# A change to a kernel

A Trainium2 kernel in Tile. Each change is traced through the code before it is run; then its result is given, and at the end why.

## The inputs

From the reference program:

~~~python
D_MODEL = 1024
BATCH = 1
SEQ = 256
DEPTH = 1
POOL_WIDTH = D_MODEL // 2
POOL_WINDOWS = (2, 4, 8, 16)
POOL_GROUPS = len(POOL_WINDOWS)
POOL_GROUP_DIM = POOL_WIDTH // POOL_GROUPS
HEAD_DIM = 64
ATTN_WIDTH = D_MODEL - POOL_WIDTH
ATTN_HEADS = ATTN_WIDTH // HEAD_DIM
MIX_WIDTH = POOL_WIDTH + ATTN_WIDTH
MOBA_BLOCK = 256
MOBA_TOPK = 3
Q_CHUNK = 128
ROPE_THETA = 10000.0
MEM_LEN = 256
XATTN_HEADS = 4
XATTN_HEAD_DIM = D_MODEL // XATTN_HEADS
D_FF = 2816
CONV_WIDTH = 3
EPS = 1e-6
kernel_name = 'hybrid_pool_moba_xattn_convffn'
_drawn_inputs = setup_inputs
def setup_inputs(seed: int = 0) -> dict:
    key = jax.random.key(seed)
    ks = jax.random.split(key, 24)
    f32 = jnp.float32
    def nrm(k, shape, scale):
        return jax.random.normal(k, shape, f32) * scale
    def gain(k, shape):
        return 1.0 + 0.1 * jax.random.normal(k, shape, f32)
    L = DEPTH
    return {
        'x': jax.random.normal(ks[0], (BATCH, SEQ, D_MODEL), f32),
        'mem': jax.random.normal(ks[1], (BATCH, MEM_LEN, D_MODEL), f32),
        'norm_mix_g': gain(ks[2], (L, D_MODEL)),
        'w_in': nrm(ks[3], (L, D_MODEL, POOL_WIDTH + 3 * ATTN_WIDTH), D_MODEL ** -0.5),
        'pool_w': nrm(ks[4], (L, POOL_GROUPS, POOL_GROUP_DIM, POOL_GROUP_DIM), POOL_GROUP_DIM ** -0.5),
        'pool_scale': gain(ks[5], (L, POOL_WIDTH)),
        'q_norm_g': gain(ks[6], (L, HEAD_DIM)),
        'k_norm_g': gain(ks[7], (L, HEAD_DIM)),
        'w_out': nrm(ks[8], (L, MIX_WIDTH, D_MODEL), MIX_WIDTH ** -0.5),
        'norm_xattn_g': gain(ks[9], (L, D_MODEL)),
        'norm_mem_g': gain(ks[10], (L, D_MODEL)),
        'w_xq': nrm(ks[11], (L, D_MODEL, D_MODEL), D_MODEL ** -0.5),
        'w_xkv': nrm(ks[12], (L, D_MODEL, 2 * D_MODEL), D_MODEL ** -0.5),
        'xq_norm_g': gain(ks[13], (L, XATTN_HEAD_DIM)),
        'xk_norm_g': gain(ks[14], (L, XATTN_HEAD_DIM)),
        'w_xo': nrm(ks[15], (L, D_MODEL, D_MODEL), D_MODEL ** -0.5),
        'norm_ffn_g': gain(ks[16], (L, D_MODEL)),
        'w_up': nrm(ks[17], (L, D_MODEL, 2 * D_FF), D_MODEL ** -0.5),
        'conv_w': nrm(ks[18], (L, CONV_WIDTH, 2 * D_FF), CONV_WIDTH ** -0.5),
        'conv_b': nrm(ks[19], (L, 2 * D_FF), 0.01),
        'w_down': nrm(ks[20], (L, D_FF, D_MODEL), D_FF ** -0.5),
    }
def setup_inputs(seed=0):
    import zlib
    import numpy as np
    out = dict(_drawn_inputs(seed))
    spreads = {}
    factors = {'q_norm_g': 4.457,
     'k_norm_g': 4.672,
     'norm_xattn_g': 5.819,
     'norm_mem_g': 4.079,
     'xq_norm_g': 5.522,
     'xk_norm_g': 5.912,
     'conv_b': 28.457,
     'norm_ffn_g': 2.77}
    for name, (base, spread) in spreads.items():
        noise = np.random.default_rng([zlib.crc32(name.encode()), seed]).standard_normal(out[name].shape)
        drawn = base * np.exp(spread * noise) if base else spread * noise
        out[name] = __import__('jax').numpy.asarray(drawn.astype(out[name].dtype))
    for name, factor in factors.items():
        out[name] = (out[name] * factor).astype(out[name].dtype)
    return out
~~~

## The kernel

This version passes the check below.

~~~python
from contextlib import ExitStack
import numpy as np
import concourse.bass as bass
import concourse.tile as tile
from concourse import mybir
from concourse._compat import with_exitstack
F32 = mybir.dt.float32
F32R = mybir.dt.float32r
I32 = mybir.dt.int32
AF = mybir.ActivationFunctionType
ALU = mybir.AluOpType
AX = mybir.AxisListType
P = 128
D = 1024
S = 256
KT = D // P
TT = S // P
DFF = 2816
NFF = DFF // P
HEADS = 8
HD = 64
XH = 4
XD = 256
WINDOWS = (2, 4, 8, 16)
EPS = 1e-6
UNIT = 1024
NEG = -float(2.0 ** 100)
LOOK = 4
LOOKS = [4, 4, 4, 4, 2, 3, 4, 2, 4, 4, 4, 1]
HOLD = [3, 1, 0]
RAW = 3
MISC = 8
FIRST = 4
WAIT_MEAN = [0]
WAIT_STAT = [2, 14, 8, 0, 0, 30]
WAIT_ROPE = [6, 6, 0]
WAIT_QK = [12, 14, 11, 25, 0, 2]
WAIT_V = [2, 10]
WAIT_MEM = [2, 2]
WAIT_SCORE = [5, 4, 0, 9, 1, 6]
WAIT_ATTN = [2, 6, 0]
WAIT_POOL = [1, 6, 0, 7, 1, 5, 2, 2, 1]
WAIT_KEY = [0, 8, 7, 2, 0, 13, 5]
WAIT_R1 = [6]
WAIT_X = [3, 0, 0, 0, 10, 0, 6, 13, 8]
WAIT_VALUE = [32]
WAIT_R2 = [6, 6, 1, 0, 1]
WAIT_LOW = [2]
WAIT_UP = [6, 4, 5, 7, 9, 8]
WAIT_LAST = [0, 1, 2, 1, 2, 1]
N_LAST = 3
SCALED = 3
WARM = 8
C_GMIX, C_X = 0, KT
FIRST_X = [0] + [C_X + k * S for k in (1, 2, 4, 8)]
FIRST_W = [0, 512, 1024, 1536, 2048]
C_GMEM, C_GX, C_GFFN = (C_X + KT * S + 8 * i for i in range(3))
C_GXQ = C_GFFN + KT
C_GXK, C_PS = C_GXQ + 2, C_GXQ + 4
C_CW = C_PS + 4
C_CB = C_CW + 3 * 2 * NFF
C_SCAL = C_CB + 2 * NFF
T_ID, T_MASK = 0, 128
T_COS, T_SIN = 384, 512
T_GQ, T_GQS, T_GK, T_GKS = 640, 704, 768, 832
T_CNT = 896
T_COLS = 960
@with_exitstack
def block_kernel(ctx: ExitStack, tc: tile.TileContext, wpack: bass.AP, xpack: bass.AP, scal: bass.AP,
                 memT: bass.AP, table: bass.AP, out: bass.AP):
    nc = tc.nc
    pe, act, dve, pool = nc.tensor, nc.scalar, nc.vector, nc.gpsimd
    const = ctx.enter_context(tc.tile_pool(name="const", bufs=1))
    wring = ctx.enter_context(tc.tile_pool(name="wring", bufs=1))
    pairs = ctx.enter_context(tc.tile_pool(name="pairs", bufs=4))
    temps = ctx.enter_context(tc.tile_pool(name="temps", bufs=1))
    small = ctx.enter_context(tc.tile_pool(name="small", bufs=1))
    psum = ctx.enter_context(tc.tile_pool(name="psum", bufs=1, space=bass.MemoryType.PSUM))
    ctx.enter_context(tc.manual_schedule())
    turn = [0]
    def bank():
        turn[0] += 1
        return psum.tile([P, 512], F32, name=f"bank{turn[0]}", tag="bank", bufs=8)
    def t2(name, dtype=F32):
        return temps.tile([P, 512], dtype, name=name, tag="t2", bufs=19)
    def t1(name):
        return temps.tile([P, S], F32, name=name, tag="t1", bufs=8)
    def pair(name, cols=KT * S):
        return pairs.tile([P, 2 * cols], F32R, name=name, tag="pair", bufs=4)
    def sm(name, n, dtype=F32):
        return small.tile([P, n], dtype, name=name)
    jobs = []
    def go(gen):
        job = [gen, True]
        jobs.append(job)
        step(job)
        return job
    def step(job):
        if next(job[0], jobs) is jobs:
            job[1] = False
    def tick():
        for job in list(jobs):
            if job[1]:
                step(job)
            if not job[1]:
                jobs.remove(job)
    def finish(*which):
        while any(job[1] for job in which):
            tick()
    def wait(n):
        for _ in range(n):
            yield
    def after(*which):
        while any(job[1] for job in which):
            yield
    sc = const.tile([P, C_SCAL], F32, name="sc")
    resid = sc[:, C_X:C_X + KT * S].rearrange("p (k s) -> p k s", k=KT)
    tab = const.tile([P, T_COLS], F32, name="tab")
    raw = {}
    split = {}
    n_units = wpack.shape[0] * 2
    next_load = [0]
    next_split = [0]
    look = [LOOKS[0]]
    def block(flat, lo, hi):
        return flat[P * lo:P * hi].rearrange("(p n) -> p n", p=P)
    def load_chunk(c, cuts=(0, 2 * UNIT), queue=nc.sync):
        raw[c] = wring.tile([P, 2 * UNIT], F32, name=f"raw{c}", tag="raw", bufs=RAW)
        for lo, hi in zip(cuts, cuts[1:]):
            load_part(c, lo, hi, queue)
        next_load[0] = c + 1
    def load_part(c, lo, hi, queue=nc.sync):
        src = wpack[c, :, lo:hi]
        if c == 0:
            src = block(wpack[c].rearrange("p n -> (p n)"), lo, hi)
        queue.dma_start(raw[c][:, lo:hi], src)
    def loads_to(c):
        while next_load[0] <= min(c, n_units // 2 - 1):
            load_chunk(next_load[0])
            if next_load[0] in side_loads:
                side_loads[next_load[0]]()
    misc = {}
    maskr = const.tile([P, 6 * P], F32R, name="maskr")
    maskr6 = maskr.rearrange("p (a s) -> p a s", a=6)
    def unit(u):
        c, i = divmod(u, 2)
        return raw[c][:, i * UNIT:(i + 1) * UNIT]
    def split_h(u, r=slice(0, UNIT), copy=act.copy):
        if u // 2 == MISC:
            for j in range(2 * (u % 2), 2 * (u % 2) + 2):
                misc[j] = maskr[:, 2 * P:] if j == 2 else t2(f"misc{j}", F32R)
                act.copy(misc[j], unit(u)[:, 512 * (j % 2):512 * (j % 2) + 512])
            return
        if u not in split:
            split[u] = [wring.tile([P, UNIT], F32R, name=f"wh{u}", tag="wh", bufs=LOOK + 3), None]
        copy(split[u][0][:, r], unit(u)[:, r])
    def split_l(u, r=slice(0, UNIT)):
        if u // 2 == MISC:
            if u % 2 == 1:
                misc["l"] = t2("misc_l", F32R)
                dve.tensor_tensor(misc["l"], unit(u)[:, 512:], misc[3].bitcast(F32), op=ALU.subtract)
            return
        if split[u][1] is None:
            split[u][1] = wring.tile([P, UNIT], F32R, name=f"wl{u}", tag="wl", bufs=LOOK + 2)
        h, l = split[u]
        dve.tensor_tensor(l[:, r], unit(u)[:, r], h[:, r].bitcast(F32), op=ALU.subtract)
    def need(u):
        while next_split[0] <= min(u + look[0] + 1, n_units):
            v = next_split[0]
            if v < n_units:
                loads_to(v // 2 + RAW - 1)
                split_h(v)
            if v > FIRST:
                split_l(v - 1)
            next_split[0] += 1
        return split.get(u)
    cnt = [0]
    def rsqrt(x, n, quick=False):
        cnt[0] += 1
        y, t = sm(f"rs{cnt[0]}y", n), sm(f"rs{cnt[0]}t", n)
        dve.tensor_scalar(y.bitcast(I32), x.bitcast(I32), -0.5, float(0x5F3759DF), op0=ALU.mult, op1=ALU.add)
        for _ in range(3):
            if quick:
                dve.tensor_tensor(t, y, y, op=ALU.mult)
                dve.scalar_tensor_tensor(t, t, -0.5, x, op0=ALU.mult, op1=ALU.mult)
                dve.scalar_tensor_tensor(y, t, 1.5, y, op0=ALU.add, op1=ALU.mult)
                continue
            pool.tensor_tensor(t, y, y, op=ALU.mult)
            pool.tensor_tensor(t, t, x, op=ALU.mult)
            pool.tensor_scalar(t, t, -0.5, 1.5, op0=ALU.mult, op1=ALU.add)
            pool.tensor_tensor(y, t, y, op=ALU.mult)
        return y
    def head_scale(name, ss, n, width, small_eps):
        x = sm(name, TT * n)
        for tt in range(TT):
            c = slice(tt * n, (tt + 1) * n)
            dve.tensor_scalar(x[:, c], ss[:, c], 1.0 / width, col(small_eps, tt), op0=ALU.mult, op1=ALU.add)
        return rsqrt(x, TT * n)
    def part_h(h, src, scale=None):
        if scale is None:
            act.copy(h, src)
        else:
            act.activation(h, src, AF.Copy, scale=scale)
    def part_l(l, src, h, scale=None):
        if scale is None:
            dve.tensor_tensor(l, src, h.bitcast(F32), op=ALU.subtract)
        else:
            dve.scalar_tensor_tensor(l, src, scale, h.bitcast(F32), op0=ALU.mult, op1=ALU.subtract)
    def evac_split(h, l, src, scale=None):
        part_h(h, src, scale)
        part_l(l, src, h, scale)
    def three(o, stat, mov, start, stop):
        pe.matmul(o, stat[0], mov[0], start=start, stop=False)
        pe.matmul(o, stat[0], mov[1], start=False, stop=False)
        pe.matmul(o, stat[1], mov[0], start=False, stop=stop)
    def halves_of(t):
        return [t[:, 0:S], t[:, S:]]
    def both(b, stat, mov, start, stop):
        n = mov.shape[1] // 2
        if start:
            pe.matmul(b, stat[0], mov, start=True, stop=False)
            pe.matmul(b[:, 0:n], stat[1], mov[:, 0:n], start=False, stop=False)
        else:
            pe.matmul(b[:, 0:n], stat[1], mov[:, 0:n], start=False, stop=False)
            pe.matmul(b, stat[0], mov, start=False, stop=stop)
    def col(t, c):
        return t[:, c:c + 1]
    def tiles(t, *dims):
        names = " ".join("abc"[:len(dims) - 1])
        sizes = dict(zip("abc", dims[:-1]))
        v = t.rearrange(f"p ({names} z s) -> p z {names} s", z=2, **sizes)
        return v[:, 0], v[:, 1], t.rearrange(f"p ({names} w) -> p {names} w", **sizes)
    rows = {}
    def row_mean(acc, name):
        b = bank()
        for tt in range(TT):
            pe.matmul(b[:, tt:tt + 1], acc[:, tt * P:(tt + 1) * P], ones, start=True, stop=True)
        yield from wait(WAIT_MEAN[0])
        v = sm("v" + name, TT)
        dve.tensor_scalar(v, b[:, 0:TT], 1.0 / D, EPS, op0=ALU.mult, op1=ALU.add)
        return v
    def times_eps(v, name):
        e = sm("e" + name, TT)
        pool.tensor_scalar(e, v, EPS, None, op0=ALU.mult)
        return e
    def row_stat(name, src, behind=None):
        yield from wait(WAIT_STAT[3 if name == "x" else 4])
        acc = t1("acc" + name)
        for k in range(KT):
            if k == 0:
                act.activation(acc, src(k), AF.Square)
            else:
                sq = t1(f"sq{name}{k}")
                act.activation(sq, src(k), AF.Square)
                pool.tensor_tensor(acc, sq, acc, op=ALU.add)
            yield from wait(WAIT_STAT[0])
        if behind:
            behind()
        yield from wait(WAIT_STAT[1])
        v = yield from row_mean(acc, name)
        rows["e" + name] = times_eps(v, name)
        yield from wait(WAIT_STAT[2 if name == "x" else 5])
        rows[name] = rsqrt(v, TT)
    def load_mem():
        rows["mT"] = [t2(f"mraw{i}") for i in range(4)]
        for i in range(4):
            nc.sync.dma_start(rows["mT"][i], memT[:, 512 * i:512 * (i + 1)])
    def mem_tile(k):
        return rows["mT"][k // 2][:, (k % 2) * S:(k % 2 + 1) * S]
    side_loads = {5: load_mem}
    def load_x(lo, hi):
        r = slice(C_X + lo * S if lo else 0, C_X + hi * S)
        nc.sync.dma_start(sc[:, r], block(xpack, r.start, r.stop))
    ones = const.tile([P, 1], F32, name="ones")
    dve.memset(ones, 1.0)
    idle = const.tile([P, P], F32, name="idle")
    dve.memset(idle, 0.0)
    warm = bank()
    for _ in range(WARM):
        pe.matmul(warm[:, 0:P], idle, idle, start=True, stop=True)
    load_x(0, 1)
    load_chunk(0, (0, 512), nc.scalar)
    load_part(0, 512, 1024, nc.scalar)
    load_x(1, 2)
    load_part(0, 1024, 1536)
    load_x(2, 4)
    load_part(0, 1536, 2048)
    load_x(4, 8)
    load_chunk(1, (0, 1024, 2048))
    load_chunk(2, (0, 1024, 2048))
    nc.sync.dma_start(tab, table)
    nc.sync.dma_start(sc[:, C_GMEM:], scal)
    xgv = tiles(pair("xg"), KT, S)
    def first_splits():
        for k in range(KT):
            r = slice(k % 2 * 512, k % 2 * 512 + 512)
            part_h(xgv[0][:, k], resid[:, k], col(sc, C_GMIX + k))
            split_h(k // 2, r, dve.tensor_copy if k == 0 else act.copy)
            part_l(xgv[1][:, k], resid[:, k], xgv[0][:, k], col(sc, C_GMIX + k))
            split_l(k // 2, r)
        next_split[0] = FIRST
    first_splits()
    def a_chunk(u0, actv, bk):
        for k in range(KT):
            w = need(u0 + k // 2)
            wv = [t[:, (k % 2) * 512:(k % 2) * 512 + 512] for t in w]
            a = [[t[:, k, tt * P:(tt + 1) * P] for t in actv[:2]] for tt in range(TT)]
            for tt in range(TT):
                pe.matmul(bk[tt], a[tt][0], wv[0], start=k == 0, stop=False)
            for tt in range(TT):
                pe.matmul(bk[tt], a[tt][1], wv[0], start=False, stop=False)
            tick()
            for tt in range(TT):
                pe.matmul(bk[tt], a[tt][0], wv[1], start=False, stop=k == KT - 1)
            tick()
    ident = tab[:, T_ID:T_ID + P]
    identr = const.tile([P, P], F32R, name="identr")
    rope_t = {}
    ggx = sm("ggx", 2)
    def rope_table(n, g, gs):
        t = const.tile([P, 2, TT, HD], F32, name="rope" + n)
        for j, (c, gg) in enumerate(((T_COS, g), (T_SIN, gs))):
            pool.tensor_tensor(t[:, j], tab[:, c:c + 2 * HD].rearrange("p (t d) -> p t d", t=TT),
                               tab[:, None, gg:gg + HD].to_broadcast([P, TT, HD]), op=ALU.mult)
        rope_t[n] = t
    def late_constants():
        act.copy(identr, ident)
        act.copy(maskr[:, 0:2 * P], tab[:, T_MASK:T_MASK + 2 * P])
        pool.tensor_tensor(ggx, sc[:, C_GXQ:C_GXQ + 2], sc[:, C_GXK:C_GXK + 2], op=ALU.mult)
    ssq = {n: sm("ss" + n, TT * HEADS) for n in "qk"}
    roped = {}
    qkT = {}
    sp, sneg = sm("sp", TT * HEADS), sm("sneg", TT * HEADS)
    def rope(n, tt, b):
        m1, m2, sq = t2(f"m1{n}{tt}"), t2(f"m2{n}{tt}"), t2(f"sq{n}{tt}")
        b4 = b.rearrange("p (h g d) -> p h g d", h=HEADS, g=2)
        m24 = m2.rearrange("p (h g d) -> p h g d", h=HEADS, g=2)
        tv = rope_t[n][:, 1, tt].rearrange("p (g d) -> p g d", g=2)
        t1b = rope_t[n][:, 0, tt][:, None, :].to_broadcast([P, HEADS, HD])
        act.activation(sq, b, AF.Square)
        dve.tensor_tensor(m1.rearrange("p (h d) -> p h d", h=HEADS), b.rearrange("p (h d) -> p h d", h=HEADS),
                          t1b, op=ALU.mult)
        yield
        for g in range(2):
            dve.tensor_tensor(m24[:, :, g], b4[:, :, 1 - g],
                              tv[:, g][:, None, :].to_broadcast([P, HEADS, HD // 2]), op=ALU.mult)
        yield
        dve.tensor_reduce(ssq[n][:, tt * HEADS:(tt + 1) * HEADS], sq.rearrange("p (h d) -> p h d", h=HEADS),
                          axis=AX.X, op=ALU.add)
        dve.tensor_tensor(m1, m1, m2, op=ALU.add)
        roped[n, tt] = m1
        yield
    def qk_job(n, bks):
        halves = [rope(n, tt, bks[tt]) for tt in range(TT)]
        for stage in range(3):
            for half in halves:
                next(half)
            yield from wait(WAIT_ROPE[stage])
        while "ex" not in rows:
            yield
        s = head_scale("h" + n, ssq[n], HEADS, HD, rows["ex"])
        if n == "q":
            pool.tensor_scalar(sp, s, HD ** -0.5, None, op0=ALU.mult)
            pool.tensor_scalar(sneg, s, -(HD ** -0.5), None, op0=ALU.mult)
        else:
            yield from wait(WAIT_QK[2])
            for tt in range(TT):
                sv = s[:, tt * HEADS:(tt + 1) * HEADS]
                kr = roped["k", tt].rearrange("p (h d) -> p h d", h=HEADS)
                dve.tensor_tensor(kr, kr, sv[:, :, None].to_broadcast([P, HEADS, HD]), op=ALU.mult)
        yield from wait(WAIT_QK[0 if n == "q" else 1])
        qkT[n] = qk[:, j_of[n] * 4 * S:(j_of[n] + 1) * 4 * S].rearrange("p (j s) -> p j s", j=4)
        bts = []
        for tt in range(TT):
            b = bank()
            for j in range(4):
                pe.transpose(b[:, j * P:(j + 1) * P], roped[n, tt][:, j * P:(j + 1) * P], ident)
            bts.append(b.rearrange("p (j s) -> p j s", j=4))
        yield from wait(WAIT_QK[4])
        for tt in range(TT):
            act.copy(qkT[n][:, :, tt * P:(tt + 1) * P], bts[tt])
        yield from wait(WAIT_QK[5])
    qk = pairs.tile([P, KT * S], F32, name="qkT", tag="pair", bufs=4)
    j_of = {"q": 0, "k": 1}
    def stat_job():
        def tables():
            rope_table("k", T_GK, T_GKS)
            rope_table("q", T_GQ, T_GQS)
        yield from row_stat("x", lambda k: resid[:, k], tables)
        late_constants()
    stat_x = go(stat_job())
    bk = [bank(), bank()]
    a_chunk(0, xgv, bk)
    job_k = go(qk_job("k", bk))
    bq = [bank(), bank()]
    look[0] = LOOKS[1]
    a_chunk(4, xgv, bq)
    job_q = go(qk_job("q", bq))
    bv = [bank(), bank()]
    look[0] = LOOKS[2]
    a_chunk(8, xgv, bv)
    vself = [t2(f"v{tt}") for tt in range(TT)]
    def v_job():
        yield from wait(WAIT_V[1])
        for tt in range(TT):
            act.activation(vself[tt], bv[tt], AF.Copy, scale=col(rows["x"], tt))
            yield from wait(WAIT_V[0])
    mgv = None
    def mem_job():
        yield from wait(WAIT_MEM[1])
        for k in range(KT):
            r = mem_tile(k)
            part_h(mgv[0][:, k], r, col(sc, C_GMEM + k))
            yield from wait(WAIT_MEM[0])
            part_l(mgv[1][:, k], r, mgv[0][:, k], col(sc, C_GMEM + k))
    mgv = tiles(pair("mg"), KT, S)
    job_v = go(v_job())
    job_m = go(mem_job())
    stat_m = go(row_stat("m", mem_tile))
    sums, recs, mxs, nbs = (sm(n, TT * HEADS) for n in ("sums", "recs", "mxs", "nbs"))
    pt0 = {}
    pt1 = {}
    def scores(tt, h0):
        n = 4 if tt == 0 else 2
        w = 512 // n
        bs = [bank().rearrange("p (h k) -> p h k", h=n) for _ in range(2)]
        def product(i, r, **flags):
            for j in range(2):
                h = h0 + 2 * i + j
                d = slice(HD * j, HD * (j + 1))
                pe.matmul(bs[j][:, i, r], qkT["q"][d, h // 2, tt * P:(tt + 1) * P], qkT["k"][d, h // 2, r], **flags)
        for b in bs:
            pe.matmul(b[:, :, w - P:], identr, maskr[:, None, P:2 * P].to_broadcast([P, n, P]), start=True, stop=False,
                      skip_group_check=tt == 1)
        if tt == 1:
            for i in range(n):
                product(i, slice(0, P), start=False, stop=False, skip_group_check=True)
        for i in range(n):
            product(i, slice(w - P, w), start=False, stop=i == n - 1, skip_group_check=tt == 1)
        return bs
    def score_job(tt, h0, bb):
        n = 4 if tt == 0 else 2
        yield from wait(WAIT_SCORE[0])
        c = slice(tt * HEADS + h0, tt * HEADS + h0 + 2 * n - 1, 2)
        dve.tensor_reduce(mxs[:, c], bb, axis=AX.X, op=ALU.max)
        dve.tensor_tensor(nbs[:, c], mxs[:, c], sneg[:, c], op=ALU.mult)
        yield from wait(WAIT_SCORE[1])
        p = t2(f"p{tt}{h0}")
        pv = p.rearrange("p (h k) -> p h k", h=n)
        for j in range(n):
            cc = tt * HEADS + h0 + 2 * j
            act.activation(pv[:, j], bb[:, j], AF.Exp, bias=col(nbs, cc), scale=col(sp, cc), accum_out=col(sums, cc))
        yield from wait(WAIT_SCORE[2])
        dve.reciprocal(recs[:, c], sums[:, c])
        for j in range(n):
            dve.tensor_scalar(pv[:, j], pv[:, j], col(recs, tt * HEADS + h0 + 2 * j), None, op0=ALU.mult)
        yield from wait(WAIT_SCORE[3])
        b = bank()
        for j in range(n):
            for ks in range(tt + 1):
                i = j * (tt + 1) + ks
                pe.transpose(b[:, i * P:(i + 1) * P], pv[:, j, ks * P:(ks + 1) * P], ident)
        yield from wait(WAIT_SCORE[4])
        if tt == 0:
            bb = b.rearrange("p (a h q) -> p a h q", a=2, h=2)
            for a in range(2):
                pt0[h0, a] = t2(f"pt0_{h0}{a}")
                act.copy(pt0[h0, a].rearrange("p (h q) -> p h q", h=2)[:, :, 0:P], bb[:, a])
        else:
            bb = b.rearrange("p (h k q) -> p h k q", h=2, k=2)
            act.copy(pt0[h0 % 2, h0 // 4].rearrange("p (h q) -> p h q", h=2)[:, :, P:], bb[:, :, 0])
            if h0 < 4:
                pt1[h0] = t2(f"pt1_{h0}")
            act.copy(pt1[h0 % 2].rearrange("p (h q) -> p h q", h=4)[:, h0 // 4 * 2:h0 // 4 * 2 + 2], bb[:, :, 1])
        yield from wait(WAIT_SCORE[5])
    cat = []
    def attn_job():
        yield from after(job_q, job_k)
        js = []
        for tt, h0 in ((0, 0), (1, 0), (1, 4)):
            bs = scores(tt, h0)
            for i in range(2):
                js.append(go(score_job(tt, h0 + i, bs[i])))
                yield from wait(WAIT_ATTN[i])
        yield from after(job_v, *js)
        for j in range(4):
            b = bank()
            for part in range(3):
                for i in range(2):
                    h = 2 * j + i
                    o = b[HD * i:HD * (i + 1), 0:S]
                    v = [t[:, h * HD:(h + 1) * HD] for t in vself]
                    p0 = pt0[i, j // 2][:, j % 2 * S:(j % 2 + 1) * S]
                    if part == 0:
                        pe.matmul(o[:, :P], v[0], p0[:, :P], start=True, stop=True)
                    elif part == 1:
                        pe.matmul(o[:, P:], v[0], p0[:, P:], start=True, stop=False)
                    else:
                        pe.matmul(o[:, P:], v[1], pt1[i][:, j * P:(j + 1) * P], start=False, stop=True)
            yield from wait(WAIT_ATTN[2])
            evac_split(cat[0][:, 4 + j], cat[1][:, 4 + j], b[:, 0:S])
    job_attn = go(attn_job())
    bu = [bank(), bank()]
    look[0] = LOOKS[3]
    a_chunk(12, xgv, bu)
    cat = tiles(pair("cat"), KT, S)
    def pool_job():
        yield from wait(WAIT_POOL[8])
        rct = [t2(f"rct{i}") for i in range(2)]
        for g, w in enumerate(WINDOWS):
            r = rct[g // 2][:, g % 2 * S:(g % 2 + 1) * S]
            pool.memset(r[:, 16:], 1.0 / w)
            pool.tensor_copy(r[:, 0:16], tab[:, T_CNT + 16 * g:T_CNT + 16 * g + 16])
        us = []
        for tt in range(TT):
            us.append((t2(f"uh{tt}", F32R), t2(f"ul{tt}", F32R)))
            part_h(us[tt][0], bu[tt], col(rows["x"], tt))
        yield from wait(WAIT_POOL[0])
        for tt in range(TT):
            part_l(us[tt][1], bu[tt], us[tt][0], col(rows["x"], tt))
        yield from wait(WAIT_POOL[1])
        bp = []
        for g2 in range(2):
            b = bank()
            for i in range(2):
                g = 2 * g2 + i
                o = b[:, i * S:(i + 1) * S].rearrange("p (a s) -> p a s", a=2)
                c = slice(g * P, (g + 1) * P)
                b0 = misc[g2][:, i * S:(i + 1) * S].rearrange("p (a s) -> p a s", a=2)
                b1 = maskr6[:, 0:g + 3:g + 2]
                pe.matmul(o, us[0][0][:, c], b0, start=True, stop=False)
                pe.matmul(o, us[0][1][:, c], b0, start=False, stop=False)
                pe.matmul(o, us[1][0][:, c], b1, start=False, stop=False)
                pe.matmul(o, us[1][1][:, c], b1, start=False, stop=True)
            yield from wait(WAIT_POOL[2])
            pf, ph, pl = t2(f"pf{g2}"), t2(f"poolh{g2}", F32R), t2(f"pooll{g2}", F32R)
            dve.tensor_tensor(pf, b, rct[g2], op=ALU.mult)
            yield from wait(WAIT_POOL[3])
            act.copy(ph, pf)
            yield from wait(WAIT_POOL[4])
            dve.tensor_tensor(pl, pf, ph.bitcast(F32), op=ALU.subtract)
            bp.append((ph, pl))
        yield from wait(WAIT_POOL[5])
        for g2 in range(2):
            b = bank()
            for i in range(2):
                g = 2 * g2 + i
                w = [misc[3][:, g * P:(g + 1) * P], misc["l"][:, g * P:(g + 1) * P]]
                three(b[:, i * S:(i + 1) * S], w, [t[:, i * S:(i + 1) * S] for t in bp[g2]], True, True)
            yield from wait(WAIT_POOL[6])
            for i in range(2):
                g = 2 * g2 + i
                evac_split(cat[0][:, g], cat[1][:, g], b[:, i * S:(i + 1) * S], col(sc, C_PS + g))
        yield from wait(WAIT_POOL[7])
    job_pool = go(pool_job())
    kn = {}
    kxv = None
    ssk = [sm(f"ssk{c}", TT * 2) for c in range(2)]
    def key_job(c, bks):
        while "em" not in rows:
            yield
        yield from wait(WAIT_KEY[6])
        for mt in range(TT):
            kn[c, mt] = t2(f"kn{c}{mt}")
            for i in range(2):
                act.activation(kn[c, mt][:, i * XD:(i + 1) * XD], bks[mt][:, i * XD:(i + 1) * XD], AF.Square,
                               accum_out=col(ssk[c], 2 * mt + i))
        yield from wait(WAIT_KEY[0])
        y = head_scale(f"hm{c}", ssk[c], 2, XD, rows["em"])
        yield from wait(WAIT_KEY[1])
        for mt in range(TT):
            for i in range(2):
                r = slice(i * XD, (i + 1) * XD)
                dve.tensor_scalar(kn[c, mt][:, r], bks[mt][:, r], col(y, 2 * mt + i), None, op0=ALU.mult)
            yield from wait(WAIT_KEY[2])
        for i in range(2):
            h = 2 * c + i
            yield from wait(WAIT_KEY[3])
            b = bank()
            for dd in range(2):
                for mt in range(TT):
                    pe.transpose(b[:, (dd * 2 + mt) * P:(dd * 2 + mt + 1) * P],
                                 kn[c, mt][:, i * XD + dd * P:i * XD + (dd + 1) * P], ident)
            bb = b.rearrange("p (d s) -> p d s", d=2)
            yield from wait(WAIT_KEY[4])
            part_h(kxv[0][:, 2 * h:2 * h + 2], bb)
            yield from wait(WAIT_KEY[5])
            part_l(kxv[1][:, 2 * h:2 * h + 2], bb, kxv[0][:, 2 * h:2 * h + 2])
    finish(job_m)
    bk0 = [bank(), bank()]
    look[0] = LOOKS[4]
    a_chunk(18, mgv, bk0)
    finish(job_k)
    kxv = tiles(pair("kx"), KT, S)
    job_key0 = go(key_job(0, bk0))
    bk1 = [bank(), bank()]
    look[0] = LOOKS[5]
    a_chunk(22, mgv, bk1)
    job_key = go(key_job(1, bk1))
    finish(job_attn, job_pool)
    halves = [0]
    def b_tile(u0, f, blocks, b, mov):
        product = both if b.shape[1] > S else three
        for k in range(blocks):
            i = f * blocks + k
            w = need(u0 + i // 8)
            wv = [t[:, (i % 8) * P:(i % 8 + 1) * P] for t in w]
            product(b, wv, mov(k), k == 0, k == blocks - 1)
            halves[0] += 1
            if halves[0] % 2 == 0 and k < blocks - 1:
                tick()
    def resid_stage(u0, actv, gain, name, phase, held):
        hv = tiles(pair(name), KT, S)
        acc = t1(name + "_acc")
        def empty(f, b):
            for z in range(2):
                dve.tensor_tensor(resid[:, f], b[:, z * S:(z + 1) * S], resid[:, f], op=ALU.add)
            g = col(sc, gain + f)
            part_h(hv[0][:, f], resid[:, f], g)
            if f == 0:
                act.activation(acc, resid[:, f], AF.Square)
            else:
                sq = t1(f"{name}_sq{f}")
                act.activation(sq, resid[:, f], AF.Square)
                pool.tensor_tensor(acc, sq, acc, op=ALU.add)
            if f < KT - 1:
                yield from wait(WAIT_LOW[0])
            part_l(hv[1][:, f], resid[:, f], hv[0][:, f], g)
        for f in range(KT):
            b = bank()
            look[0] = HOLD[2] if f >= KT - HOLD[held] else LOOKS[phase]
            b_tile(u0, f, KT, b, lambda k: actv[2][:, k])
            go(empty(f, b))
            tick()
        look[0] = LOOKS[phase + 1]
        return hv, acc
    h1, acc1 = resid_stage(26, cat, C_GX, "h1", 6, 0)
    xqv = tiles(pair("xq"), KT, S)
    sqp = {}
    r1 = []
    ptv = []
    def r1_job():
        yield from wait(WAIT_R1[0])
        r1.append(times_eps((yield from row_mean(acc1, "1")), "1"))
    job_r1 = []
    def x_job(hp):
        hs = (2 * hp, 2 * hp + 1)
        yield from after(job_key0, job_key, *job_r1)
        bs = [bank() for _ in range(TT)]
        for tt in range(TT):
            for i, h in enumerate(hs):
                o = bs[tt][:, i * XD:(i + 1) * XD]
                for dd in range(2):
                    q = [t[:, 2 * h + dd, tt * P:(tt + 1) * P] for t in xqv[:2]]
                    three(o, q, [t[:, 2 * h + dd] for t in kxv[:2]], dd == 0, dd == 1)
            if tt == 0:
                b = bank()
                for t in range(TT):
                    for i, h in enumerate(hs):
                        pe.matmul(b[:, 2 * t + i:2 * t + i + 1], sqp[h][:, t * P:(t + 1) * P], ones, start=True,
                                  stop=True)
            yield from wait(WAIT_X[0])
            if tt == 0:
                s2 = head_scale(f"hx{hp}", b, 2, XD, r1[0])
                pool.tensor_scalar(s2, s2, XD ** -0.5, None, op0=ALU.mult)
        pvs = []
        mx, nb, sums2, rec = (sm(f"{n}{hp}", 2 * TT) for n in ("xmx", "xnb", "xsum", "xrec"))
        for tt in range(TT):
            bb = bs[tt].rearrange("p (h k) -> p h k", h=2)
            c = slice(2 * tt, 2 * tt + 2)
            dve.tensor_reduce(mx[:, c], bb, axis=AX.X, op=ALU.max)
            dve.scalar_tensor_tensor(nb[:, c], mx[:, c], -1.0, s2[:, c], op0=ALU.mult, op1=ALU.mult)
            yield from wait(WAIT_X[1])
            pv = t2(f"xp{hp}{tt}").rearrange("p (h k) -> p h k", h=2)
            for j in range(2):
                cc = 2 * tt + j
                act.activation(pv[:, j], bb[:, j], AF.Exp, bias=col(nb, cc), scale=col(s2, cc),
                               accum_out=col(sums2, cc))
            pvs.append(pv)
        yield from wait(WAIT_X[2])
        for tt in range(TT):
            c = slice(2 * tt, 2 * tt + 2)
            dve.reciprocal(rec[:, c], sums2[:, c])
            for j in range(2):
                dve.tensor_scalar(pvs[tt][:, j], pvs[tt][:, j], col(rec, 2 * tt + j), None, op0=ALU.mult)
            yield from wait(WAIT_X[3])
        yield from wait(WAIT_X[4])
        if not ptv:
            ptv.extend(tiles(pair("xpt"), XH, TT, S))
        for j, h in enumerate(hs):
            b = bank()
            bb = b.rearrange("p (m q) -> p m q", m=TT)
            for mt in range(TT):
                for tt in range(TT):
                    pe.transpose(bb[:, mt, tt * P:(tt + 1) * P], pvs[tt][:, j, mt * P:(mt + 1) * P], ident)
            yield from wait(WAIT_X[5])
            part_h(ptv[0][:, h], bb)
            yield from wait(WAIT_X[6])
            part_l(ptv[1][:, h], bb, ptv[0][:, h])
        yield from wait(WAIT_X[7])
    def xq_empty(f, b):
        q = t1(f"xq{f}")
        act.copy(q, b[:, S:])
        dve.tensor_tensor(q, b[:, 0:S], q, op=ALU.add)
        g = col(ggx, f % 2)
        part_h(xqv[0][:, f], q, g)
        sq = t1(f"xsq{f}")
        act.activation(sq, q, AF.Square)
        if f % 2 == 0:
            sqp[f // 2] = sq
        else:
            pool.tensor_tensor(sqp[f // 2], sq, sqp[f // 2], op=ALU.add)
        if f < KT - 1:
            yield from wait(WAIT_LOW[0])
        part_l(xqv[1][:, f], q, xqv[0][:, f], g)
    jobs_x = []
    for f in range(KT):
        b = bank()
        b_tile(34, f, KT, b, lambda k: h1[2][:, k])
        if f == 0:
            job_r1.append(go(r1_job()))
        go(xq_empty(f, b))
        tick()
        if f % 4 == 3:
            def x_start(hp):
                yield from wait(WAIT_X[8])
                yield from x_job(hp)
            jobs_x.append(go(x_start(f // 4)))
    vxv = None
    def value_job(c, bks):
        for mt in range(TT):
            o = [t[:, mt, c * 512:(c + 1) * 512] for t in vxv[:2]]
            part_h(o[0], bks[mt], col(rows["m"], mt))
            part_l(o[1], bks[mt], o[0], col(rows["m"], mt))
        yield from wait(WAIT_VALUE[0])
    bv0 = [bank(), bank()]
    look[0] = LOOKS[8]
    a_chunk(42, mgv, bv0)
    vxv = tiles(pair("vx"), TT, XH * XD)
    go(value_job(0, bv0))
    bv1 = [bank(), bank()]
    a_chunk(46, mgv, bv1)
    oxv = tiles(pair("ox"), KT, S)
    finish(*jobs_x)
    go(value_job(1, bv1))
    for h in range(XH):
        b = bank()
        for dd in range(2):
            o = b[:, dd * S:(dd + 1) * S]
            for mt in range(TT):
                v = [t[:, mt, h * XD + dd * P:h * XD + (dd + 1) * P] for t in vxv[:2]]
                three(o, v, [t[:, h, mt] for t in ptv[:2]], mt == 0, mt == TT - 1)
        evac_split(oxv[0][:, 2 * h:2 * h + 2], oxv[1][:, 2 * h:2 * h + 2], b.rearrange("p (d s) -> p d s", d=2))
    h2, acc2 = resid_stage(50, oxv, C_GFFN, "h2", 9, 1)
    r2b = const.tile([P, S], F32, name="r2b")
    hs2 = None
    r2_ready = []
    acts = []
    def r2_job():
        yield from wait(WAIT_R2[0])
        v2 = yield from row_mean(acc2, "2")
        r2 = rsqrt(v2, TT, True)
        yield from wait(WAIT_R2[1])
        b = bank()
        for tt in range(TT):
            pe.matmul(b[:, tt * P:(tt + 1) * P], col(r2, tt).to_broadcast([P, P]), ident, start=True, stop=True)
        yield from wait(WAIT_R2[2])
        dve.tensor_copy(r2b, b[:, 0:S])
        r2_ready.append(True)
        yield from wait(WAIT_R2[3])
        ts = []
        for j in range(KT // 2):
            ts.append(t2(f"hs{j}").rearrange("p (k s) -> p k s", k=2))
            for k in range(2):
                dve.scalar_tensor_tensor(ts[j][:, k], resid[:, 2 * j + k], col(sc, C_GFFN + 2 * j + k), r2b,
                                         op0=ALU.mult, op1=ALU.mult)
            part_h(hs2[0][:, 2 * j:2 * j + 2], ts[j])
        yield from wait(WAIT_R2[4])
        for j in range(KT // 2):
            part_l(hs2[1][:, 2 * j:2 * j + 2], ts[j], hs2[0][:, 2 * j:2 * j + 2])
    def up_half(o, b):
        act.copy(o, b[:, S:])
        yield from wait(WAIT_LOW[0])
        dve.tensor_tensor(o, b[:, 0:S], o, op=ALU.add)
    def up_job(i, src, scaled):
        pause = WAIT_LAST if i >= NFF - N_LAST else WAIT_UP
        yield from wait(WAIT_LOW[0])
        if not scaled:
            while not r2_ready:
                yield
            src2 = src.rearrange("p (g s) -> p g s", g=2)
            dve.tensor_tensor(src2, src2, r2b[:, None, :].to_broadcast([P, 2, S]), op=ALU.mult)
        y = t2(f"y{i}")
        for g in range(2):
            f = i + g * NFF
            act.activation(y[:, g * S:(g + 1) * S], src[:, g * S:(g + 1) * S], AF.Identity, bias=col(sc, C_CB + f),
                           scale=col(sc, C_CW + 2 * 2 * NFF + f))
        yield from wait(pause[1])
        for j in (1, 2):
            for g in range(2):
                f = i + g * NFF
                uu, yy = src[:, g * S:(g + 1) * S], y[:, g * S:(g + 1) * S]
                dve.scalar_tensor_tensor(yy[:, j:], uu[:, :S - j], col(sc, C_CW + (2 - j) * 2 * NFF + f), yy[:, j:],
                                         op0=ALU.mult, op1=ALU.add)
        yield from wait(pause[2])
        sg = t2(f"sg{i}")
        act.activation(sg[:, 0:S], y[:, 0:S], AF.Silu)
        yield from wait(pause[3])
        dve.tensor_tensor(sg[:, S:], sg[:, 0:S], y[:, S:], op=ALU.mult)
        yield from wait(pause[4])
        h, l = (t[:, i % 8] for t in acts[i // 8][:2])
        part_h(h, sg[:, S:])
        yield from wait(pause[5])
        part_l(l, sg[:, S:], h)
    job_r2 = []
    jobs_up = []
    look[0] = LOOKS[10]
    for i in range(NFF):
        up = t2(f"up{i}")
        if i == 0:
            hs2 = tiles(pair("hs2"), KT, S)
            job_r2.append(go(r2_job()))
        scaled = i >= SCALED
        hv = hs2 if scaled else h2
        if i == SCALED:
            finish(job_r2[0])
        for g in range(2):
            b = bank()
            b_tile(58, 2 * i + g, KT, b, lambda k: hv[2][:, k])
            go(up_half(up[:, g * S:(g + 1) * S], b))
            if g == 0:
                tick()
        if i % 8 == 0:
            acts.append(tiles(pair(f"act{i // 8}"), KT, S))
        jobs_up.append(go(up_job(i, up, scaled)))
        tick()
    def act_tile(k):
        finish(jobs_up[k])
        return acts[k // 8][2][:, k % 8]
    look[0] = LOOKS[11]
    for f in range(KT):
        last = f == KT - 1
        b = bank()[:, 0:S] if last else bank()
        b_tile(102, f, NFF, b, (lambda k: halves_of(act_tile(k))) if last else act_tile)
        o = t2(f"o{f}")[:, 0:S]
        for z, add in enumerate((resid[:, f], o)[:1 if last else 2]):
            dve.tensor_tensor(o, b[:, z * S:(z + 1) * S], add, op=ALU.add)
        nc.sync.dma_start(out[:, f], o)
def _tiles(w):
    k, f = w.shape
    return w.reshape(k // P, P, f // P, P).transpose(2, 0, 1, 3)
def _pack(inputs, band):
    g = {n: np.asarray(inputs[n])[0] for n in ("w_in", "w_xkv", "w_out", "w_xq", "w_xo", "w_up", "w_down", "pool_w")}
    def rows(w):
        return w.reshape(KT, P, -1).transpose(1, 0, 2).reshape(P, -1)
    def cols(w):
        return _tiles(w).transpose(2, 0, 1, 3).reshape(P, -1)
    wi, kv = g["w_in"], g["w_xkv"]
    up = g["w_up"].reshape(D, 2, NFF, P).transpose(0, 2, 1, 3).reshape(D, 2 * DFF)
    parts = [rows(wi[:, 512 * i:512 * (i + 1)]) for i in (2, 1, 3, 0)]
    parts.append(np.concatenate([band, g["pool_w"].transpose(1, 0, 2).reshape(P, 512)], axis=1))
    parts += [rows(kv[:, 512 * i:512 * (i + 1)]) for i in (0, 1)]
    parts += [cols(g["w_out"]), cols(g["w_xq"])]
    parts += [rows(kv[:, 512 * i:512 * (i + 1)]) for i in (2, 3)]
    parts += [cols(g["w_xo"]), cols(up), cols(g["w_down"])]
    w = np.concatenate(parts, axis=1)
    w = np.ascontiguousarray(w.reshape(P, -1, 2 * UNIT).transpose(1, 0, 2))
    w[0] = _blocks(w[0], FIRST_W).reshape(P, -1)
    return w
def _blocks(a, cuts):
    return np.concatenate([a[:, lo:hi].reshape(-1) for lo, hi in zip(cuts, cuts[1:])])
def _shape_constants():
    t = np.arange(S)
    half = HD // 2
    inv = np.float32(10000.0) ** (-np.arange(half, dtype=np.float32) / np.float32(half))
    ang = t.astype(np.float32)[:, None] * inv[None, :].astype(np.float32)
    cos, sin = np.cos(ang).astype(np.float32), np.sin(ang).astype(np.float32)
    cos2 = np.concatenate([cos, cos], 1).reshape(TT, P, HD).transpose(1, 0, 2).reshape(P, -1)
    sin2 = np.concatenate([-sin, sin], 1).reshape(TT, P, HD).transpose(1, 0, 2).reshape(P, -1)
    mask = np.where(np.arange(P)[None, :] <= np.arange(P)[:, None], 0.0, NEG).astype(np.float32)
    fixed = np.concatenate([np.eye(P, dtype=np.float32), np.zeros((P, P), np.float32), mask, cos2, sin2], 1)
    b0, b1, rc = [], [], []
    for w in WINDOWS:
        n = np.minimum(t + 1, w)
        m = ((t[:, None] <= t[None, :]) & (t[:, None] > t[None, :] - w)).astype(np.float32)
        m[t, t] -= n
        b0.append(m[:P])
        b1.append(m[P:, P:])
        rc.append((np.float32(1.0) / n.astype(np.float32)))
    band = np.concatenate(b0 + b1, 1).astype(np.float32)
    rcnt = np.broadcast_to(np.concatenate([r[:16] for r in rc])[None, :], (P, 64)).astype(np.float32)
    return fixed.astype(np.float32), band, rcnt
def kernel(**inputs):
    import concourse.bacc as _bacc
    from concourse.bass_utils import run_bass_kernel_spmd as _run
    a = {n: np.asarray(v) for n, v in inputs.items()}
    fixed, band, rcnt = _shape_constants()
    def part(v):
        return v.reshape(-1, P).T
    def lay(v):
        return v[0].T.reshape(KT, P, S).transpose(1, 0, 2).reshape(P, KT * S)
    x = np.concatenate([part(a["norm_mix_g"][0]), lay(a["x"])], 1)
    scal = np.concatenate(
        [part(a[n][0]) for n in ("norm_mem_g", "norm_xattn_g", "norm_ffn_g", "xq_norm_g", "xk_norm_g", "pool_scale")]
        + [part(a["conv_w"][0, j]) for j in range(3)] + [part(a["conv_b"][0])], 1)
    def row(v):
        return np.broadcast_to(v[None, :], (P, HD))
    def swap(v):
        return np.concatenate([v[HD // 2:], v[:HD // 2]])
    gq, gk = a["q_norm_g"][0], a["k_norm_g"][0]
    table = np.concatenate([fixed, row(gq), row(swap(gq)), row(gk), row(swap(gk)), rcnt], 1)
    arrays = {
        "wpack": _pack(a, band), "xpack": _blocks(x, FIRST_X), "scal": scal, "memT": lay(a["mem"]), "table": table,
    }
    arrays = {n: np.ascontiguousarray(v) for n, v in arrays.items()}
    nc = _bacc.Bacc("TRN2", target_bir_lowering=False, num_devices=1)
    args = [nc.dram_tensor(n, v.shape, mybir.dt.from_np(v.dtype), kind="ExternalInput").ap() for n, v in arrays.items()]
    args.append(nc.dram_tensor("out", (P, KT, S), F32, kind="ExternalOutput").ap())
    with tile.TileContext(nc) as tc:
        block_kernel(tc, *args)
    r = _run(nc, [arrays], core_ids=[0])
    got = r.results[0]["out"]
    return np.ascontiguousarray(got.transpose(2, 1, 0).reshape(1, S, D))
~~~

## The check

Each version is built for the chip and then run in the instruction-level simulator with its race detector on. The run must end, and the outputs must be finite and agree with the reference within bounds. A version can fail by a data race, a semaphore race, a deadlock, NaN or inf, wrong values, a read of memory that it has not written, or a refusal by the build. The simulator fills memory that was never written with NaN and refuses most reads of bytes that still belong to an earlier tile. Tile gives a tile its slot at its first write; tiles of one tag take their slots in the order in which the code first writes them, while other ready work may be reordered; a deadlock over slots is found when the kernel is built. The race detector takes semaphore waits and drains, with what follows from them, as order. Queue order serves between TensorE's matmuls and transposes, except in the row-tile case below; on another engine it does not order a compute instruction's write after an earlier compute instruction's read, whatever the distance. It also counts as data races, when nothing orders them, two engines on one PSUM bank and 32-partition quadrant, reads included; two matmuls from different row tiles of one tiling mode into one bank and quadrant; and two Pool instructions in which different Q7 cores both read or both write the same 16 partitions, the cores being counted from each operand's start partition. A wait on an engine's compute instruction covers its earlier compute instructions. Most reads of SBUF or PSUM bytes last written under another tensor's name are refused, padding included.

## Change 1, to the kernel above

~~~diff
--- before.py
+++ after.py
@@ -34,12 +34,12 @@
 WAIT_MEAN = [0]
 WAIT_STAT = [2, 14, 8, 0, 0, 30]
 WAIT_ROPE = [6, 6, 0]
-WAIT_QK = [12, 14, 11, 25, 0, 2]
+WAIT_QK = [16, 14, 11, 25, 0, 2]
 WAIT_V = [2, 10]
 WAIT_MEM = [2, 2]
-WAIT_SCORE = [5, 4, 0, 9, 1, 6]
-WAIT_ATTN = [2, 6, 0]
-WAIT_POOL = [1, 6, 0, 7, 1, 5, 2, 2, 1]
+WAIT_SCORE = [3, 4, 2, 7, 1, 6]
+WAIT_ATTN = [1, 15, 0]
+WAIT_POOL = [1, 12, 0, 4, 1, 5, 2, 2, 1]
 WAIT_KEY = [0, 8, 7, 2, 0, 13, 5]
 WAIT_R1 = [6]
 WAIT_X = [3, 0, 0, 0, 10, 0, 6, 13, 8]
@@ -420,24 +420,30 @@
     sums, recs, mxs, nbs = (sm(n, TT * HEADS) for n in ("sums", "recs", "mxs", "nbs"))
     pt0 = {}
     pt1 = {}
-    def scores(tt, h0):
-        n = 4 if tt == 0 else 2
-        w = 512 // n
-        bs = [bank().rearrange("p (h k) -> p h k", h=n) for _ in range(2)]
-        def product(i, r, **flags):
-            for j in range(2):
-                h = h0 + 2 * i + j
-                d = slice(HD * j, HD * (j + 1))
-                pe.matmul(bs[j][:, i, r], qkT["q"][d, h // 2, tt * P:(tt + 1) * P], qkT["k"][d, h // 2, r], **flags)
-        for b in bs:
-            pe.matmul(b[:, :, w - P:], identr, maskr[:, None, P:2 * P].to_broadcast([P, n, P]), start=True, stop=False,
-                      skip_group_check=tt == 1)
-        if tt == 1:
+    def scores(groups):
+        out = []
+        for tt, h0 in groups:
+            n = 4 if tt == 0 else 2
+            out.append([bank().rearrange("p (h k) -> p h k", h=n) for _ in range(2)])
+        for (tt, h0), bs in zip(groups, out):
+            for b in bs:
+                n, w = b.shape[1], b.shape[2]
+                pe.matmul(b[:, :, w - P:], identr, maskr[:, None, P:2 * P].to_broadcast([P, n, P]), start=True,
+                          stop=False, skip_group_check=tt == 1)
+        for (tt, h0), bs in zip(groups, out):
+            n, w = bs[0].shape[1], bs[0].shape[2]
+            def product(i, r, **flags):
+                for j in range(2):
+                    h = h0 + 2 * i + j
+                    d = slice(HD * j, HD * (j + 1))
+                    pe.matmul(bs[j][:, i, r], qkT["q"][d, h // 2, tt * P:(tt + 1) * P], qkT["k"][d, h // 2, r],
+                              **flags)
+            if tt == 1:
+                for i in range(n):
+                    product(i, slice(0, P), start=False, stop=False, skip_group_check=True)
             for i in range(n):
-                product(i, slice(0, P), start=False, stop=False, skip_group_check=True)
-        for i in range(n):
-            product(i, slice(w - P, w), start=False, stop=i == n - 1, skip_group_check=tt == 1)
-        return bs
+                product(i, slice(w - P, w), start=False, stop=i == n - 1, skip_group_check=tt == 1)
+        return out
     def score_job(tt, h0, bb):
         n = 4 if tt == 0 else 2
         yield from wait(WAIT_SCORE[0])
@@ -476,12 +482,13 @@
     cat = []
     def attn_job():
         yield from after(job_q, job_k)
+        yield from wait(WAIT_ATTN[1])
         js = []
-        for tt, h0 in ((0, 0), (1, 0), (1, 4)):
-            bs = scores(tt, h0)
+        groups = ((0, 0), (1, 0), (1, 4))
+        for (tt, h0), bs in zip(groups, scores(groups)):
             for i in range(2):
                 js.append(go(score_job(tt, h0 + i, bs[i])))
-                yield from wait(WAIT_ATTN[i])
+                yield from wait(WAIT_ATTN[0])
         yield from after(job_v, *js)
         for j in range(4):
             b = bank()
~~~

### Trace

1. The diff, hunk by hunk.
 - Constants: `WAIT_QK[0]` 12→16, `WAIT_SCORE` [5,4,0,9,..]→[3,4,2,7,..], `WAIT_ATTN` [2,6,0]→[1,15,0], `WAIT_POOL[1]` 6→12, `WAIT_POOL[3]` 7→4. These move job steps in tick time, and so the life of tag "bank" (bufs=8) and tag "t2" (bufs=19).
 - `scores(groups)`: takes six banks in one call. All six mask matmuls come first, then the products of the three groups.
 - `attn_job`: a pause of 15 ticks before `scores`, one call for three groups, then a pause of 1 between `go(score_job(..))` calls.

2. Operands of `scores`. For tt=0, `b.shape` is [128,4,128], so n=4, w=128 and the mask covers columns 0:128 of each head. For tt=1, n=2, w=256 and the mask covers 128:256. Do the products keep their operands? Group (1,4), i=1, j=1 gives h=7, d=64:128, h//2=3, bank `bs[1]`, as before. `product` is redefined in each trip and is called inside that trip, so its `h0`, `tt` and `bs` are the current ones. `return out` gives pairs that `zip(groups, scores(groups))` unpacks. Values and shapes hold.

3. Row tiles. Products with j=0 use partitions 0:64 and write `bs[0]`; j=1 uses 64:128 and writes `bs[1]`. Two different row tiles never share a bank. The mask matmul uses all 128 rows. It comes first in each bank, and MATMULs start and complete in program order by the Trainium skill's TensorE page, so its bit-clearing precedes the products. For tt=1, columns 0:128 have clear bits after the mask's `start=True`, so the first product overwrites and the masked half accumulates. This closes.

4. Tick times, with T=0 at `go(stat_job())`. `stat_x`: k at T=2k, loop exit at T=16, 14 more ticks, so `rows["ex"]` is set at T=30; late constants follow at T=38. `a_chunk(0)` spends ticks 1..16 (two for each of eight k). `job_k` starts at 16: rope steps at 16, 22, 28, `head_scale` at 30, multiply at 41, transposes and copies at 55, end at 57.

5. `a_chunk(4)` spends 17..32. `job_q` starts at 32: steps at 32, 38, 44, `head_scale` at 44, then `WAIT_QK[0]`=16 gives transposes and copies at T=60, end at 62. `a_chunk(8)` spends 33..48. At 48 start `job_v` (reads `bv` at 58 and 60), `job_m`, `stat_m` and `job_attn`. `job_attn` sees both jobs done in tick 62, since `job_q` stands earlier in the list, and 15 yields later reaches `scores` at T=77.

6. `a_chunk(12)` spends 49..64. `job_pool` starts at 64: part_h of `bu` at 65, part_l at 66, and after 12 ticks its first product bank at T=78. `finish(job_m)` uses ticks 65 and 66, because `job_m` runs 50 + 8·2 = 66. Then `bk0 = [bank(), bank()]` are first written before tick 67; `a_chunk(18)` spends 67..82.

7. `stat_m`: k=0 at 48, loop exit at 64, `WAIT_STAT[1]`=14, so `row_mean` asks for a bank at T=78.

8. How many banks are in use at T=77? `bk`, `bq`, `bv`, `bu` have had their last readers (22, 38, 60, 66), and the q and k transposes were copied at 60 and 55. `bk0` holds 2; its readers are in `key_job`, started at 82, reading at 87 and later. `scores` adds 6 and writes all of them in that tick. The total is 8 of 8.

9. When does the first of the eight come free? Score jobs start at 77..82, one per tick. The first does its `tensor_reduce` at 77+3=80 and its last read, the `Exp` activation, at 84. Yet at T=78 two more banks are first written in code order: `row_mean(acc, "m")`, then the pool product `b`. The ninth bank therefore comes before any reader that could free one.

10. Could this merely stall TensorE, with the readers emitted later still running? In code order, DVE first meets `dve.tensor_scalar(v, b[:, 0:TT], ...)` of `row_mean` at 78, which waits for the blocked matmul. The kernel opens `tc.manual_schedule()`, which keeps VectorE's written order, so the reduce at 80, which `nbs` and then `Exp` need, stands behind it. That is a cycle when the written order is kept.

11. Could a reordering of ready work break it, the reduce being ready? The `Exp` writes `p = t2("p00")`, first written at T=84. In tag t2, `pf0` is first written at T=78 by `dve.tensor_tensor(pf, b, rct[g2], ...)`, and first writes of one tag keep code order. `pf0` needs the pool bank `b`, which follows the `row_mean` bank, and that one needs a bank freed by an `Exp`. The `Exp` must come after `pf0`. So `Exp` → `pf0` → pool bank → `row_mean` bank → freed bank → `Exp`. The other holder, `bk0`, is first read by a Square into `kn`, a t2 tile later still. The cycle closes under reordering too.

12. Is this pressure new? With the old constants `scores(0,0)` ran at T=58, (1,0) at 66 and (1,4) at 74, two banks each, with `Exp` steps at 67, 69, 75, 77, 83, 85. At T=78 only `bk0` and the two banks of (1,4) were held, with a transpose or two. There was room for the `row_mean` bank. The old pacing `yield from wait(WAIT_ATTN[i])` between groups kept the sum low.

13. Other places. `WAIT_POOL[3]`=4 moves `act.copy(ph, pf)`, which reads a tile already written, and the steps of `job_pool` after it. `WAIT_SCORE[2]`=2 moves the reciprocal after `Exp`; the data dependence remains. Nothing else changes an operand.

14. Weighing. Arithmetic, row tiles and accumulation hold. The certain fault is the bank count: two `bk0` banks plus six score banks fill PSUM, and the ninth first write at T=78 precedes every freeing read, with t2 order closing the cycle against reordering. The forecast is a slot deadlock found at build. The remaining doubt is a miscount of ticks, though the margin is wide: 78 against 84.

Verdict before the run: it deadlocks (chance of passing: 8 in 100).

### Result

The version deadlocked.

~~~text
DeadlockException: Deadlock detected!
Tile raw14_782 (needed by I-783, InstDMACopy from kernel.py::136) is waiting for a slot of tag 'raw' of pool 'wring' (bufs=3); all of that tag's slots are held by raw11_547, raw12_627, raw13_692.
Tile bank23_762 (needed by I-763, InstMatmult from kernel.py::237) is waiting for a slot of tag 'bank' of pool 'psum' (bufs=8); all of that tag's slots are held by bank15_674, bank16_675, bank17_724, bank18_725, bank19_726, bank20_727, bank21_728, bank22_729.
If the tiles on a line above must be live at the same time, raise bufs= for their tag or give some of them another tag.
  line 926, in kernel: with tile.TileContext(nc) as tc:
~~~

## Trying a fix

Steps 8 to 11 found this fault. The wanted `bank23_762` is the `row_mean` bank of `stat_m`; the eight holders are `bk0` (`bank15_674`, `bank16_675`) and the six score banks 17 to 22. The `raw14_782` line likely only follows. `WAIT_ATTN[1]`=15 brings `scores` too late, at T=77.

~~~diff
--- before.py
+++ after.py
@@ -39,5 +39,5 @@
 WAIT_MEM = [2, 2]
 WAIT_SCORE = [3, 4, 2, 7, 1, 6]
-WAIT_ATTN = [1, 15, 0]
+WAIT_ATTN = [1, 4, 0]
 WAIT_POOL = [1, 12, 0, 4, 1, 5, 2, 2, 1]
 WAIT_KEY = [0, 8, 7, 2, 0, 13, 5]
~~~

`scores` now runs at T=66 beside `bu`: eight banks. The `part_l` of `bu`, later in that tick, frees two before `bk0` takes them. `Exp` steps fall at 73 to 78, so `row_mean` at 78 finds room. Tag t2 peaks at 18 of 19 tiles, at T=78, 82 and 83. The risk is a tick miscount at the exact fit of eight banks; order and operands stay, so passing is likely. Chance of passing: 86 in 100.

The patched version passed the check.

The run confirms that the build finds slots and that the outputs agree; the patched version was not run on a chip. It does not confirm the ticks or the t2 peak of the forecast, since no run printed them. A recount in written order finds the 18 tiles at T=82 and 83, but 17 at T=78, because the last read of `misc0` is written before `pf0`. The patch cures the fault and adds no order. It gives up 11 of the 15 ticks of pause and keeps the six-bank call. The other changed pauses were not tested alone.

## Why change 1 failed

The rule comes from the settled facts on slots: first writes of one tag keep code order, so once the tag is full, the last use of some holder must be able to run before the new tile's first write. A last use written later serves only if it can be reordered ahead and does not itself wait for that write, by data or by the order of first writes in a tag. Before the change, `yield from wait(WAIT_ATTN[i])` spread the calls of two banks each: the `Exp` steps of group (0,0) were written before the banks of (1,4) were taken, and those of (1,0) before the `row_mean` bank.

On a chip. The build stops while the instructions are being ordered, so no program exists and nothing reaches a chip.

The trace in hindsight. The forecast of a slot deadlock at build was right, and steps 8 and 9 decided it. The recount agrees with their ticks. The result settles the doubt about "a miscount of ticks" as far as the printed holders and the waiter show it. The t2 link of step 11, `Exp` after `pf0`, appears in no line of the message and stays untested. The trace did not foresee the raw14 line. It named no second fault, and the patched version, with one pause shortened, showed none.

To carry over. When a change batches allocations of one tag or shifts pauses between interleaved jobs, list the tag's holders at the tick of each next first write and check that, where they fill the tag, the last use of some holder is written before it or can run ahead of it without waiting for it.
